# A change to a kernel

A Trainium2 kernel in raw Bass. Each change is traced through the code before it is run; then its result is given, and at the end why.

## The inputs

From the reference program:

~~~python
D_MODEL = 2048
BATCH = 1
SEQ = 256
DEPTH = 2
MIX_WIDTH = D_MODEL
HEAD_DIM = 128
ATTN_WIDTH = MIX_WIDTH // 2
N_HEADS = ATTN_WIDTH // HEAD_DIM
POOL_WIDTH = MIX_WIDTH - ATTN_WIDTH
POOL_WINDOWS = (2, 4, 8, 16)
N_POOL_GROUPS = len(POOL_WINDOWS)
POOL_GROUP = POOL_WIDTH // N_POOL_GROUPS
IN_WIDTH = 3 * ATTN_WIDTH + POOL_WIDTH
DILATED_CONFIGS = ((128, 1), (512, 4), (2048, 16))
Q_BLOCK = 64
ROPE_DIM = HEAD_DIM // 4
ROPE_THETA = 500000.0
D_FF = 4 * D_MODEL
EPS = 1e-6
NEG_BIG = -1e30
kernel_name = "hybrid_dilated_attn_multiscale_pool_encoder"
_drawn_inputs = setup_inputs
def setup_inputs(seed: int = 0) -> dict:
    key = jax.random.key(seed)
    ks = jax.random.split(key, 16)
    f32 = jnp.float32
    def gain(k, n):
        return 1.0 + 0.05 * jax.random.normal(k, (DEPTH, n), f32)
    x = jax.random.normal(ks[0], (BATCH, SEQ, D_MODEL), f32)
    positions = jnp.broadcast_to(jnp.arange(SEQ, dtype=jnp.int32), (BATCH, SEQ))
    return {
        "x": x,
        "positions": positions,
        "g_mix_pre": gain(ks[1], D_MODEL),
        "w_in": jax.random.normal(ks[2], (DEPTH, D_MODEL, IN_WIDTH), f32) * D_MODEL ** -0.5,
        "g_attn_out": gain(ks[3], ATTN_WIDTH),
        "w_pool": jax.random.normal(ks[4], (DEPTH, N_POOL_GROUPS, POOL_GROUP, POOL_GROUP), f32) * POOL_GROUP ** -0.5,
        "pool_scale": 1.0 + 0.1 * jax.random.normal(ks[5], (DEPTH, POOL_WIDTH), f32),
        "g_pool_out": gain(ks[6], POOL_WIDTH),
        "w_out": jax.random.normal(ks[7], (DEPTH, MIX_WIDTH, D_MODEL), f32) * MIX_WIDTH ** -0.5,
        "g_mix_post": gain(ks[8], D_MODEL),
        "g_ffn_pre": gain(ks[9], D_MODEL),
        "w_up": jax.random.normal(ks[10], (DEPTH, D_MODEL, D_FF), f32) * D_MODEL ** -0.5,
        "w_down": jax.random.normal(ks[11], (DEPTH, D_FF, D_MODEL), f32) * D_FF ** -0.5,
        "g_ffn_post": gain(ks[12], D_MODEL),
    }
def setup_inputs(seed=0):
    import zlib
    import numpy as np
    out = dict(_drawn_inputs(seed))
    spreads = {}
    factors = {}
    for name, (base, spread) in spreads.items():
        noise = np.random.default_rng([zlib.crc32(name.encode()), seed]).standard_normal(out[name].shape)
        drawn = base * np.exp(spread * noise) if base else spread * noise
        out[name] = __import__('jax').numpy.asarray(drawn.astype(out[name].dtype))
    for name, factor in factors.items():
        out[name] = (out[name] * factor).astype(out[name].dtype)
    return out
~~~

## The kernel

This version passes the check below. Parts that the changes do not touch are left out, as marked.

~~~python
import numpy as np
import concourse.bass as bass
from concourse import mybir
F32 = mybir.dt.float32
F32R = mybir.dt.float32r
I32 = mybir.dt.int32
ALU = mybir.AluOpType
ACT = mybir.ActivationFunctionType
AX = mybir.AxisListType
P = 128
D = 2048
SEQ = 256
# ... lines 13 to 18 left out
D_FF = 4 * D
# ... lines 20 to 23 left out
CH = 512
KT = D // P
PAIRS = 4
FF_GROUPS = D_FF // D
UNITS_A = 8
CHUNKS = D // CH
HU_B1 = 2 * UNITS_A
HU_B2 = HU_B1 + CHUNKS
HU_F = HU_B2 + CHUNKS
HU_GROUP = 4 * CHUNKS
# ... lines 34 to 36 left out
ACC_F = ACC_B2 + CHUNKS
# ... lines 38 to 50 left out
COL_X1, COL_P, COL_A, COL_POST1, COL_X2, COL_POST2 = 0, 2, 4, 6, 8, 10
# ... lines 52 to 58 left out
POST_LAYER = 14
POST_SLOT = {(1, 0, 3): 0, (1, 1, 2): 1, (1, 1, 3): 0, (0, 0, 3): 0, (0, 1, 3): 1}
LAST_LAYER = 2
EDGE = max(WINDOWS) // 2
RING = 2 * PAIRS
RAW = PAIRS
XG_SLOTS = 2
T_INIT = POST_LAYER // 2
# ... lines 67 to 72 stand in the diff
    m, e = np.frexp(v)
    return float(np.ldexp(np.trunc(np.ldexp(m, bits)), int(e) - bits))
def build(nc, x_in, positions, g_mix_pre, w_in, g_attn_out, w_pool, pool_scale, g_pool_out,
          w_out, g_mix_post, g_ffn_pre, w_up, w_down, g_ffn_post, out):
    top = [((nc.sbuf_base + 31) // 32) * 32]
    def region(nbytes):
        at = top[0]
        top[0] += (nbytes + 31) // 32 * 32
        assert top[0] <= nc.sbuf_usable_end, top[0]
        return at
    def at(name, shape, dtype, offset):
        return nc.alloc_sbuf_tensor_at(name, shape, dtype, offset=offset)
    def own(name, shape, dtype=F32):
        return at(name, shape, dtype, region(4 * int(np.prod(shape[1:]))))
    x = own("x", [P, T, D])
    raw = own("raw", [P, RAW, 2 * CH])
    w_hi = own("w_hi", [P, RING, 2 * CH], F32R)
    w_lo = own("w_lo", [P, RING, 2 * CH], F32R)
# ... lines 91 to 100 left out
    f_hi = at("f_hi", [P, KT, SEQ], F32R, r_f)
    f_lo = at("f_lo", [P, KT, SEQ], F32R, r_f + 4 * KT * SEQ)
# ... lines 103 to 110 left out
    y_sum = at("y_sum", [P, 2 * SEQ], F32, r_f + 4 * KT * SEQ + 16 * SEQ)
    r_acc = region(4 * T * D)
    acc = at("acc", [P, T, D], F32, r_acc)
    pooled_all = at("pooled_all", [P, 2 * len(WINDOWS), SEQ], F32, r_acc)
    pooled_hi = at("pooled_hi", [P, 2 * len(WINDOWS), SEQ], F32R, r_acc)
    tmp_i = at("tmp_i", [P, T, SEQ], I32, r_acc + 4 * D)
    tmp = [at(f"tmp{n}", [P, T, SEQ], F32, r_acc + 4 * D + 2048 * (n + 1)) for n in range(3)]
    r_qkv = region(4 * 6 * T * CH)
    assert r_qkv == r_acc + 4 * T * D
    proj = at("proj", [P, UNITS_A, T, CH], F32, r_acc + 4 * D)
    r_pooled = r_acc + 4 * D + 4 * 6 * T * CH
    pooled = at("pooled", [P, 2 * len(WINDOWS), SEQ], F32, r_pooled)
    pooled_lo = at("pooled_lo", [P, 2 * len(WINDOWS), SEQ], F32R, r_pooled)
    junk = at("junk", [P, CH], F32, r_qkv + 4 * T * CH)
    h_f = at("h_f", [P, T, 4, P], F32, r_qkv + 8 * T * CH)
    act_f = at("act_f", [P, T, CH], F32, r_qkv)
    r_post = region(4 * D)
    post_row = at("post_row", [P, D], F32, r_post)
    w_pool_s = at("w_pool_s", [P, len(WINDOWS) * 2, GROUP], F32, r_post)
# ... lines 130 to 135 stand in the diff
    rows_mix = at("rows_mix", [2 * KT, P], F32, r_f)
    rows_others = at("rows_others", [5 * KT, P], F32, r_f + 4 * P)
    gains_d = own("gains_d", [P, 2, DEPTH + 1, KT])
    gains_half = own("gains_half", [P, 3, DEPTH + 1, KT // 2])
    gain = own("gain", [P, G_LAYER])
    cos_t = own("cos_t", [P, T, ROPE // 2])
    sin_t = own("sin_t", [P, T, ROPE // 2])
# ... lines 143 to 146 left out
    rstd = own("rstd", [P, 12])
# ... lines 148 to 158 left out
    acc_pair = [nc.alloc_psum_tensor(f"acc_pair{t}", [P, 2, CH], F32) for t in range(T)]
    acc_bank = [pair[:, 0, :] for pair in acc_pair]
    s_bank = [pair[:, 1, :] for pair in acc_pair]
    t_bank = [nc.alloc_psum_tensor(f"t_bank{n}", [P, CH], F32) for n in range(2)]
    o_bank = nc.alloc_psum_tensor("o_bank", [P, CH], F32)
    ssa_bank = nc.alloc_psum_tensor("ssa_bank", [P, CH], F32)
    sem = nc.alloc_semaphore
    gains_loaded, others_loaded, pos_loaded = (sem("gains_loaded"), sem("others_loaded"),
                                               sem("pos_loaded"))
    ones_made, warm_done = sem("ones_made"), sem("warm_done")
    x_loaded = [sem(f"x_loaded{n}") for n in range(2 * CHUNKS)]
    raw_loaded = [sem(f"raw_loaded{p}") for p in range(RAW)]
    raw_used, h_f_ready = sem("raw_used"), sem("h_f_ready")
    pool_w_loaded = sem("pool_w_loaded")
    post_row_loaded = sem("post_row_loaded")
    stored = sem("stored")
    hi_made, lo_made, w_used = sem("hi_made"), sem("lo_made"), sem("w_used")
    acc_done = sem("acc_done")
    acc_free = [sem(f"acc_free{t}") for t in range(T)]
    tb_done = [sem(f"tb_done{n}") for n in range(2)]
    tb_free = [sem(f"tb_free{n}") for n in range(2)]
    x_ready, xg_ready = sem("x_ready"), sem("xg_ready")
    st_hi, st_lo = sem("st_hi"), sem("st_lo")
    h_hi_made, h_lo_made = sem("h_hi_made"), sem("h_lo_made")
    sq_done, mean_ready, rstd_ready = sem("sq_done"), sem("mean_ready"), sem("rstd_ready")
# ... lines 184 to 189 stand in the diff
    ident_made, table_step, count_ready, bias_ready = (sem("ident_made"), sem("table_step"),
                                                      sem("count_ready"), sem("bias_ready"))
    angle_ready, rope_table_ready = sem("angle_ready"), sem("rope_table_ready")
    row_done, row_ready = sem("row_done"), sem("row_ready")
    pooled_made, pooled_hi_made = sem("pooled_made"), sem("pooled_hi_made")
    wp_hi_made = sem("wp_hi_made")
    u_step, pooled_ready, y_done = sem("u_step"), sem("pooled_ready"), sem("y_done")
    y_squared, y_hi_made, y_lo_made = sem("y_squared"), sem("y_hi_made"), sem("y_lo_made")
    y_summed, ssy_done = sem("y_summed"), sem("ssy_done")
    rope_step = sem("rope_step")
    qk_hi_made = sem("qk_hi_made")
    s_done, score_ready, max_ready = sem("s_done"), sem("score_ready"), sem("max_ready")
    exp_done, rden_ready, prob_ready = sem("exp_done"), sem("rden_ready"), sem("prob_ready")
    o_done, o_squared, o_summed = sem("o_done"), sem("o_squared"), sem("o_summed")
    ssa_done = sem("ssa_done")
    def h_cols(t):
        return slice(t * P, (t + 1) * P)
    def c_cols(c):
        return slice(c * CH, (c + 1) * CH)
    def halves(row):
        return row.rearrange("p (a n) -> p a n", a=2)
    def in_turn(row):
        return row.rearrange("p (a n) -> p n a", a=2)
    def put_back(row):
        return row.rearrange("p (n a) -> p a n", a=2)
    ld = bass.ds
# ... lines 216 to 221 left out
    def result_stands(eng, t, result, hu):
        if t == 0:
            eng.wait_ge(acc_done, result + 1)
        else:
            eng.wait_ge(w_used, RING + PAIRS * hu + PAIRS)
    with nc.Block() as block:
        @block.sync
        def _(sp):
            x_rows = x_in[0].rearrange("(t p) d -> t p d", p=P)
            def load_x(t, c):
                sp.dma_start(x[:, t, c_cols(c)], x_rows[t][:, c_cols(c)]
                             ).then_inc(x_loaded[t * CHUNKS + c], 16)
            def load_half(w, l, row, col, hu, which=range(PAIRS)):
                for p in which:
                    sp.wait_ge(lo_made, hu * PAIRS + p + 1)
                    src = w[ld(l, 1), ld(row + p * 2 * P, 2 * P), ld(col, CH)]
                    sp.dma_start(raw[:, p, :].rearrange("p (k c) -> p k c", k=2),
                                 src.rearrange("a (k p) c -> p (a k) c", p=P)
                                 ).then_inc(raw_loaded[p], 16)
            def load_unit(w, l, row, col, hu):
                load_half(w, l, row, col, hu)
                load_half(w, l, row + HALF_W, col, hu + 1)
            def load_post_row(g, l):
                src = g[ld(l, 1), :].to_broadcast([P, D])
                sp.dma_start(post_row[:, :], src).then_inc(post_row_loaded, 16)
            def load_wide(l, g, j, hu):
# ... lines 248 to 254 stand in the diff
                hu = l * HU_LAYER + HU_F + g * HU_GROUP
                with sp.Fori(0, CHUNKS) as u:
                    load_unit(w_up, l, 0, g * D + u * CH, hu + u * 2)
                load_wide(l, g, 0, hu + 2 * CHUNKS)
                if not last:
                    load_wide(l, g, 1, hu + 2 * CHUNKS + PAIR_HALVES)
                    return
                with sp.Fori(2, CHUNKS) as c:
                    load_unit(w_down, l, g * D, c * CH, hu + 2 * CHUNKS + c * 2)
# ... lines 264 to 274 left out
            sp.wait_ge(raw_used, 1)
# ... lines 276 to 285 left out
            for l in range(DEPTH):
# ... lines 287 to 290 left out
                sp.wait_ge(acc_done, l * ACC_LAYER + 1)
                sp.wait_ge(post_ready, T_INIT + l * POST_LAYER)
                if l > 0:
                    sp.wait_ge(last_ready, l * LAST_LAYER)
                sp.dma_start(w_pool_s[:, :, :],
                             w_pool[ld(l, 1)].rearrange("a g (c p) d -> p (a g c) d", p=P)
                             ).then_inc(pool_w_loaded, 16)
                load_unit(w_in, l, 0, 3 * HALF_W + CH, hu + 4)
                with sp.Fori(1, 6) as u:
                    load_unit(w_in, l, 0, u * CH, hu + 4 + u * 2)
                sp.wait_ge(pooled_ready, l * 8 + 8)
                load_post_row(g_mix_post, l)
                with sp.Fori(0, CHUNKS) as c:
                    load_half(w_out, l, HALF_W, c * CH, hu + HU_B1 + c)
                with sp.Fori(0, CHUNKS) as c:
# ... lines 306 to 314 stand in the diff
                for c in range(CHUNKS):
                    sp.wait_ge(x_ready, 16 * DEPTH + t * CHUNKS + c + 1)
                    sp.dma_start(out_rows[t][:, c_cols(c)], x[:, t, c_cols(c)]).then_inc(stored, 16)
            sp.wait_ge(stored, 16 * T * CHUNKS)
        @block.tensor
        def _(pe):
            def pair(t, p, hu, half, hi, lo, k0, bank, first, last, result):
                slot = half * PAIRS + p
                begin, end = first and p == 0, last and p == PAIRS - 1
                if begin:
                    pe.wait_ge(acc_free[t], result + 1)
                if t == 0:
                    pe.wait_ge(lo_made, hu * PAIRS + p + 1 + RAW)
                for k in range(2):
                    kt = k0 + 2 * p + k
                    xh, xl = hi[:, kt, h_cols(t)], lo[:, kt, h_cols(t)]
                    wh = in_turn(w_hi[:, slot, c_cols(k)])
                    wl = in_turn(w_lo[:, slot, c_cols(k)])
                    pe.matmul(bank[:, :], xh, wh, start=begin and k == 0, stop=False)
                    pe.matmul(bank[:, :], xh, wl, start=False, stop=False)
                    mm = pe.matmul(bank[:, :], xl, wh, start=False, stop=end and k == 1)
                if t == 1:
                    mm.then_inc(w_used, 1)
                elif end:
                    mm.then_inc(acc_done, 1)
# ... lines 340 to 347 left out
            def turned_unit(hu, result, before=None):
                for n in range(4):
                    b, half = n % 2, n // 2
                    if half == 0:
                        pe.wait_ge(acc_free[b], result + 1)
                    for p in range(PAIRS):
                        slot = half * PAIRS + p
                        if before is not None:
                            before(n, p)
                        if b == 0:
                            pe.wait_ge(lo_made, (hu + half) * PAIRS + p + 1 + RAW)
# ... lines 359 to 364 left out
                        for m, k, col in places:
                            x_hi = h_both[:, 2 * slot + k, 0, :]
                            mm = pe.matmul(acc_pair[b][:, m, 0:SEQ], w_lo[:, slot, col:col + P],
                                           x_hi.rearrange("p (a n) -> p n a", a=2),
                                           start=False, stop=(slot, k) == (7, 1))
                        if b == 1:
                            mm.then_inc(w_used, 1)
                    if (b, half) == (0, 1):
                        mm.then_inc(acc_done, 1)
# ... lines 374 to 417 left out
            def first_slot(t, k):
                mm = pe.matmul(acc_bank[t][:, :], h_f[:, t, k, :], in_turn(raw[:, 0, c_cols(k)]),
# ... lines 420 to 451 left out
            for l in range(DEPTH):
# ... lines 453 to 457 left out
                def spread_rstd(n, p):
                    if (n, p) == (0, 2):
                        pe.wait_ge(rstd_ready, T + l * RS_LAYER + RS_X1 + T)
                        for t in range(T):
                            mm = pe.matmul(o_bank[:, h_cols(t)],
# ... lines 463 to 469 left out
                def pool_out(g):
# ... lines 471 to 473 left out
                    for m in range(2):
                        for ct in range(2):
                            out_m = s_bank[g % 2][:, m * SEQ:(m + 1) * SEQ]
                            wh, wl = (part[:, 2 * g + ct, m * P:(m + 1) * P] for part in (wp_hi, wp_lo))
# ... lines 478 to 480 left out
                            mm = pe.matmul(out_m, wh, pl, start=False, stop=ct == 1)
                    mm.then_inc(y_done, 1)
                def sum_y():
                    pe.wait_ge(y_summed, l * 4 + 4)
                    for t in range(T):
                        for m in range(2):
                            mm = pe.matmul(ssa_bank[:, T + t:T + t + 1],
# ... lines 488 to 503 left out
                def scores(c):
                    for e in range(2):
# ... lines 506 to 510 left out
                        for t in range(T):
# ... lines 512 to 516 left out
                            mm = pe.matmul(out_t, ql, kh, start=False, stop=True)
# ... lines 518 to 529 left out
                def mix_values(c):
                    if c == 0:
                        for t in range(T):
                            pe.wait_ge(acc_free[t], a0 + 8 + 1)
# ... lines 534 to 536 left out
                    for e in range(2):
                        h = 2 * c + e
                        pe.wait_ge(tb_free[e], l * 8 + 2 * c + 2)
                        for kt in range(T):
                            mm = pe.matmul(o_bank[:, e * SEQ:(e + 1) * SEQ],
                                           proj[:, 6 + h // 4, kt, h_cols(h % 4)],
                                           probs_t[:, e, kt, :], start=kt == 0, stop=kt == 1)
                    mm.then_inc(o_done, 1)
# ... lines 545 to 574 left out
                for c0 in range(0, CHUNKS, 2):
                    for t in range(T):
                        for c in (c0, c0 + 1):
                            for p in range(PAIRS):
# ... lines 579 to 585 left out
                                if (c, t, p) == (0, 0, 0):
                                    pe.wait_ge(o_summed, l * 4 + 4)
                                    for tt in range(T):
                                        for e in range(2):
                                            o = e * SEQ + tt * P
                                            mm = pe.matmul(ssa_bank[:, tt:tt + 1],
                                                           o_sqsum[:, o:o + P], ones[:, :],
                                                           start=e == 0, stop=e == 1)
                                    mm.then_inc(ssa_done, 1)
                                if (c, t, p) == (2, 1, 3):
                                    h_turns(l, 1, (0, 1))
                                if (c, t) == (3, 1) and p in (1, 2):
                                    h_turns(l, 1, (p + 1,))
                def turn_f(t):
                    pe.wait_ge(f_ready, l * 32 + t + 1)
                    for j in range(4):
# ... lines 602 to 626 stand in the diff
                                    mm.then_inc(acc_done, 1)
                                elif i == SLOTS - 1:
                                    mm.then_inc(third_done, 1)
                def group(g, first, last):
                    hu = hu0 + HU_F + g * HU_GROUP
                    r = a0 + ACC_F + g * (2 * CHUNKS)
                    if first:
# ... lines 634 to 637 left out
                                turn_f(0)
                        unit(hu, r, h_hi, h_lo, up_first, True)
                        def up_second(n, p):
                            if (n, p) == (1, 2):
                                turn_f(1)
                        turned_unit(hu + 2, r + 1, up_second)
                    with pe.Fori(2 if first else 0, CHUNKS) as u:
# ... lines 645 to 650 stand in the diff
                        unit(hu + HU_GROUP - 4, r + 2 * CHUNKS - 2, f_hi, f_lo)
                        unit(hu + HU_GROUP - 2, r + 2 * CHUNKS - 1, f_hi, f_lo, down_last, True)
                    else:
                        down_wide(g, 1, hu + 2 * CHUNKS + PAIR_HALVES, r + CHUNKS + 2)
                group(0, True, False)
                with pe.Fori(1, FF_GROUPS - 1) as g:
                    group(g, False, False)
                group(FF_GROUPS - 1, False, True)
        @block.scalar
        def _(act):
            def split_hi(hu, half, which=range(PAIRS)):
                for p in which:
                    act.wait_ge(raw_loaded[p], hu * 16 + 16)
                    act.wait_ge(w_used, hu * PAIRS + p + 1)
                    act.copy(w_hi[:, half * PAIRS + p, :], raw[:, p, :]).then_inc(hi_made, 1)
            def h_hi_pair(bank, g, dst):
# ... lines 667 to 671 left out
            def stationary_hi(i, dst, slot, k):
                act.wait_ge(xg_ready, i + 1)
                act.copy(dst, xg[:, slot, :].rearrange("p (k n) -> p k n", k=k)).then_inc(st_hi, 1)
# ... lines 675 to 691 left out
            def activate(l, t):
                result_stands(act, t, l * ACC_LAYER + ACC_F, l * HU_LAYER + HU_F + 1)
                act.activation(halves(act_f[:, t, :]), put_back(acc_bank[t]), ACT.Relu
                               ).then_inc(acc_free[t], 1)
                act.wait_ge(acc_free[t], 1 + l * ACC_LAYER + ACC_F + 1)
# ... lines 697 to 708 left out
            def take_proj(l, u, t):
                act.wait_ge(rstd_ready, T + l * RS_LAYER + RS_X1 + t + 1)
                result_stands(act, t, l * ACC_LAYER + u, l * HU_LAYER + u * 2 + 1)
                act.mul(halves(proj_out(u, t)), put_back(acc_bank[t]), rstd[:, COL_X1 + t:COL_X1 + t + 1]
                        ).then_inc(acc_free[t], 1)
# ... lines 714 to 751 left out
            for l in range(DEPTH):
# ... lines 753 to 840 left out
                def take_mix(t, c):
                    act.wait_ge(rstd_ready, T + l * RS_LAYER + RS_P + 1)
                    result_stands(act, t, a0 + ACC_B1 + c, hu0 + HU_B1 + c)
                    act.mul(halves(acc[:, t, c_cols(c)]), put_back(acc_bank[t]),
                            rstd[:, COL_P + t:COL_P + t + 1]).then_inc(acc_free[t], 1)
                for c in range(CHUNKS):
# ... lines 847 to 851 left out
                    act.activation(o_sq[:, :], o_bank[:, :], ACT.Square).then_inc(o_squared, 1)
# ... lines 853 to 864 left out
                def post_square(base, n, result, t, c):
                    act.wait_ge(acc_free[t], 1 + result + 1)
                    act.wait_ge(sq_done, l * SQ_LAYER + base + n)
                    act.activation(junk[:, :], acc[:, t, ld(c * CH, CH)], ACT.Square,
                                   accum_out=ss_post[:, t, ld(c, 1)]).then_inc(sq_done, 1)
# ... lines 870 to 877 left out
                hu_f = hu0 + HU_F
# ... lines 879 to 887 left out
                split_hi(hu_f + 1, 1, (0,))
                def f_chunk_hi(t):
                    act.wait_ge(tb_done[t], l * TB_LAYER + TB_F + 1)
                    act.copy(f_out(f_hi, 0, t), t_bank[t][:, :].rearrange("p (k n) -> p k n", k=4)
                             ).then_inc(fhi_made, 1)
                def turned_hi(g, u, b):
                    act.wait_ge(f_ready, l * 32 + g * 8 + u * 2 + b + 1)
# ... lines 895 to 904 stand in the diff
                    if first:
                        h_first_unit(l, 1, hu)
                        split_hi(hu + 2, 0)
                        f_chunk_hi(0)
                        split_hi(hu + 3, 1, (0, 1, 2))
                        activate(l, 1)
                        split_hi(hu + 3, 1, (3,))
                        f_chunk_hi(1)
                        for u in range(1, CHUNKS):
                            if u > 1:
# ... lines 915 to 926 stand in the diff
                            post_square(SQ_F, ff_order(t, c), r + c, t, c)
                    c = 2
                    split_hi(hu + 8 + c * 2 + 2, 0)
                    post_square(SQ_F, c * 2, r + c, 0, c)
                    split_hi(hu + 8 + c * 2 + 3, 1)
                    post_square(SQ_F, c * 2 + 1, r + c, 1, c)
                    c = CHUNKS - 1
                    post_square(SQ_F, 2 * c, r + c, 0, c)
                    if l < DEPTH - 1:
                        split_hi(hu + HU_GROUP, 0, (0, 1, 2))
                        act.wait_ge(gain_ready, 4 + 2 * l + 2)
                        h_chunks(l + 1, 0, (0, 1))
                        split_hi(hu + HU_GROUP, 0, (3,))
                        h_chunks(l + 1, 0, (2,))
                    post_square(SQ_F, 2 * c + 1, r + c, 1, c)
                    if l < DEPTH - 1:
                        split_hi(hu + HU_GROUP + 1, 1, (0,))
# ... lines 944 to 950 left out
        def _(dve):
            def split_lo(hu, half, which=range(PAIRS)):
                for p in which:
                    dve.wait_ge(hi_made, hu * PAIRS + p + 1)
                    slot = half * PAIRS + p
                    dve.tensor_tensor(w_lo[:, slot, :], raw[:, p, :],
                                      w_hi[:, slot, :].bitcast(F32), ALU.subtract
                                      ).then_inc(lo_made, 1)
# ... lines 959 to 968 left out
            def add_posts(l, h, which):
                for i in which:
# ... lines 971 to 973 left out
                    part = acc[:, t, c_cols(c)]
                    if (h, t, c) in POST_SLOT:
                        part = xg[:, POST_SLOT[h, t, c], :]
                    if (t, c) == (0, CHUNKS - 1):
                        dve.wait_ge(last_ready, l * LAST_LAYER + h)
                    elif (l, i) == (DEPTH, 2 * CHUNKS - 1):
                        dve.wait_ge(last_ready, l * LAST_LAYER + 1)
                    else:
                        dve.wait_ge(post_ready, l * POST_LAYER + h * T_INIT
                                    + post_order(h, t, c) + 1)
                    dve.scalar_tensor_tensor(x[:, t, c_cols(c)], part,
                                             rstd[:, col:col + 1], x[:, t, c_cols(c)],
                                             ALU.mult, ALU.add).then_inc(x_ready, 1)
            def last_gain(l, h, t, result):
                c = CHUNKS - 1
                dve.wait_ge(post_row_loaded, l * 32 + 16 * (2 - h))
                dve.wait_ge(acc_free[t], 1 + result + 1)
                dve.tensor_tensor(xg[:, POST_SLOT[h, t, c], :], acc[:, t, c_cols(c)],
                                  post_row[:, c_cols(c)], ALU.mult).then_inc(last_ready, 1)
            def h_chunks(l, h, which):
                for i in which:
                    t, c = i // CHUNKS, i % CHUNKS
                    g = (G_MIX, G_FFN)[h] + 4 * c
                    for n in range(2):
                        dve.wait_ge(h_hi_made, h_pair(l, h, i) + 2)
                        for j in (2 * n, 2 * n + 1):
                            lo = dve.scalar_tensor_tensor(
# ... lines 1001 to 1005 left out
            def squares(l, which):
                for c in which:
# ... lines 1008 to 1013 left out
                    part = x[:, 1, c_cols(c)]
# ... lines 1015 to 1059 left out
            def h_chunk(t, c):
                for n in range(2):
                    dve.wait_ge(h_hi_made, 2 * (2 * c + t) + 2)
                    for j in (2 * n, 2 * n + 1):
                        g = G_MIX + 4 * c + j
                        lo = dve.scalar_tensor_tensor(
# ... lines 1066 to 1120 left out
            for l in range(DEPTH):
# ... lines 1122 to 1151 left out
                def pool_rows(g):
# ... lines 1153 to 1166 left out
                    part = pooled_all[:, 2 * g:2 * g + 2, :]
# ... lines 1168 to 1223 left out
                def y_rest(g):
                    dve.wait_ge(y_hi_made, l * 4 + g + 1)
                    for m in range(2):
                        col = G_POOL + 2 * g + m
                        lo = dve.scalar_tensor_tensor(
# ... lines 1229 to 1301 left out
                def mixed(t, c):
                    result_stands(dve, t, a0 + ACC_B2 + c, hu0 + HU_B2 + c)
                    dst = halves(acc[:, t, c_cols(c)])
# ... lines 1305 to 1312 left out
                dve.tensor_scalar(mean_sq[:, COL_A:COL_A + 2], ssa_bank[:, 0:2],
                                  1.0 / HALF_W, EPS, ALU.mult, ALU.add).then_inc(mean_ready, 1)
# ... lines 1315 to 1336 left out
                def f_chunk_lo(t):
                    dve.wait_ge(fhi_made, l * 32 + t + 1)
                    dve.tensor_tensor(f_out(f_lo, 0, t),
                                      t_bank[t][:, :].rearrange("p (k n) -> p k n", k=4),
                                      f_out(f_hi, 0, t).bitcast(F32), ALU.subtract
                                      ).then_inc(flo_made, 1)
                def turned_square(g, u, b):
# ... lines 1344 to 1346 left out
                    dve.tensor_reduce(act_f[:, b, :].rearrange("p (k a n) -> p k a n", k=2, a=2),
                                      acc_pair[b][:, :, :].rearrange("p k (s n a) -> p k a n s",
                                                                     s=2, a=2),
                                      AX.X, ALU.add).then_inc(acc_free[b], 1)
                    dve.wait_ge(acc_free[b], 1 + a0 + ACC_F + g * 8 + u + 1)
                    dve.scalar_tensor_tensor(z, z, 0.0, z, ALU.max, ALU.mult
                                             ).then_inc(f_ready, 1)
                def turned_lo(g, u, b):
                    dve.wait_ge(fhi_made, l * 32 + g * 8 + u * 2 + b + 1)
                    dve.tensor_tensor(f_part(f_lo, u, b),
                                      act_f[:, b, :].rearrange("p (k n) -> p k n", k=2),
                                      f_part(f_hi, u, b).bitcast(F32), ALU.subtract
                                      ).then_inc(flo_made, 1)
                def down_sum(g, c, t, first, bank):
                    dst = halves(acc[:, t, ld(c * CH, CH)])
                    over_mean = rstd[:, COL_X2 + t:COL_X2 + t + 1]
                    if first:
                        dve.tensor_scalar(dst, put_back(bank), over_mean, None, ALU.mult
                                          ).then_inc(acc_free[t], 1)
                    else:
                        dve.scalar_tensor_tensor(dst, put_back(bank), over_mean, dst,
                                                 ALU.mult, ALU.add).then_inc(acc_free[t], 1)
                def narrow_sum(g, c, t):
                    result_stands(dve, t, a0 + ACC_F + g * 8 + CHUNKS + c,
                                  hu0 + HU_F + g * HU_GROUP + 2 * CHUNKS + c * 2 + 1)
                    down_sum(g, c, t, False, acc_bank[t])
                def wide_sums(g, j, first):
                    result = a0 + ACC_F + g * 8 + CHUNKS + 2 * j
                    hu = hu0 + HU_F + g * HU_GROUP + 2 * CHUNKS + PAIR_HALVES * j
                    for t in range(T):
                        for c in range(2):
                            if t == 0:
                                dve.wait_ge(acc_done, result + c + 1)
                            elif c == 0:
                                dve.wait_ge(third_done, wide_done(l, g, j))
# ... lines 1382 to 1407 stand in the diff
                        f_chunk_lo(0)
                        split_lo(hu + 3, 1)
                        f_chunk_lo(1)
# ... lines 1411 to 1421 stand in the diff
                    c = 2
                    split_lo(hu + 8 + c * 2 + 2, 0)
                    narrow_sum(g, c, 0)
                    split_lo(hu + 8 + c * 2 + 3, 1, (0, 1))
                    narrow_sum(g, c, 1)
                    split_lo(hu + 8 + c * 2 + 3, 1, (2, 3))
                    c = CHUNKS - 1
                    for src, at_col in ((gains_d, G_MIX), (gains_half, G_ATTN)):
                        n = src.shape[1] * src.shape[3]
                        dve.tensor_copy(gain[:, at_col:at_col + n],
                                        src[:, :, ld(l + 1, 1), :].rearrange("p y a k -> p (y a) k")
# ... lines 1433 to 1455 left out
        def _(pool):
            def stationary_lo(i, hi, lo, slot, k):
                pool.wait_ge(st_hi, i + 1)
                pool.tensor_tensor(lo, xg[:, slot, :].rearrange("p (k n) -> p k n", k=k),
                                   hi.bitcast(F32), ALU.subtract).then_inc(st_lo, 1)
# ... lines 1461 to 1468 left out
            def post_gain(l, h, t, c):
                pool.wait_ge(sq_done, l * SQ_LAYER + (SQ_F, SQ_B2)[h]
                             + (ff_order, mix_order)[h](t, c) + 1)
                part = acc[:, t, c_cols(c)]
                pool.tensor_tensor(part, part, post_row[:, c_cols(c)], ALU.mult
                                   ).then_inc(post_ready, 1)
            def side_gain(h, t, c, result):
                pool.wait_ge(acc_free[t], 1 + result + 1)
                pool.tensor_tensor(xg[:, POST_SLOT[h, t, c], :], acc[:, t, c_cols(c)],
                                   post_row[:, c_cols(c)], ALU.mult).then_inc(post_ready, 1)
            pool.sem_inc(st_lo, XG_SLOTS)
            pool.sem_inc(rstd_ready, T)
            pool.sem_inc(post_ready, T_INIT)
# ... lines 1482 to 1493 left out
            def rope_tables():
# ... lines 1495 to 1507 left out
                for unit in (2.0 ** 20, 2.0 ** 9):
# ... lines 1509 to 1513 left out
                    part = whole - round(whole)
# ... lines 1515 to 1621 left out
~~~

## The check

Each version is built for the chip and then run in the instruction-level simulator with its race detector on. The run must end, and the outputs must be finite and agree with the reference within bounds. A version can fail by a data race, a semaphore race, a deadlock, NaN or inf, wrong values, a read of memory that it has not written, or a refusal by the build. The simulator fills memory that was never written with NaN and refuses most reads of bytes that still belong to an earlier tile. The race detector takes semaphore waits and drains, with what follows from them, as order. Queue order serves between TensorE's matmuls and transposes, except in the row-tile case below; on another engine it does not order a compute instruction's write after an earlier compute instruction's read, whatever the distance. It also counts as data races, when nothing orders them, two engines on one PSUM bank and 32-partition quadrant, reads included; two matmuls from different row tiles of one tiling mode into one bank and quadrant; and two Pool instructions in which different Q7 cores both read or both write the same 16 partitions, the cores being counted from each operand's start partition. A wait on an engine's compute instruction covers its earlier compute instructions. Most reads of SBUF or PSUM bytes last written under another tensor's name are refused, padding included.

## Change 1, to the kernel above

~~~diff
--- before.py
+++ after.py
@@ -67,6 +67,10 @@
 SLOTS = 2 * RING
 PAIR_HALVES = SLOTS // PAIRS
 WIDE_LAYER = 2 * FF_GROUPS - 1
+SEVEN_AT = (0, RING)
+K_ORDER = ((4, 5, 0, 1, 2, 3, 8, 9, 6, 7, 10, 11, 12, 13, 14, 15), tuple(range(2 * RING)))
+def seven_no(l, g, n):
+    return (l * FF_GROUPS + g) * len(SEVEN_AT) + n
 def wide_done(l, g, j):
     return l * WIDE_LAYER + g * 2 + j + 1
 def trunc_bits(v, bits):
@@ -130,6 +134,14 @@
     r_xg = region(4 * XG_SLOTS * CH)
     xg = at("xg", [P, XG_SLOTS, CH], F32, r_xg)
     rope_tmp = at("rope_tmp", [P, 4, 4, 4, ROPE // 2], F32, r_xg)
+    q_sum = at("q_sum", [P, 4, CH], F32, r_post)
+    t_hi = at("t_hi", [P, 3, CH], F32R, r_qkv + 12 * CH)
+    t_sum = at("t_sum", [P, 3, CH], F32, r_qkv + 24 * CH)
+    t_lo = at("t_lo", [P, 3, CH], F32R, r_qkv + 24 * CH)
+    s_hi = [at("s_hi0", [P, 4, P], F32R, r_qkv + 36 * CH), at("s_hi1", [P, 4, P], F32R, r_qkv + 44 * CH)]
+    r_s = (r_qkv + 40 * CH, r_xg)
+    s_sum = [at(f"s_sum{n}", [P, 4, P], F32, r_s[n]) for n in range(2)]
+    s_lo = [at(f"s_lo{n}", [P, 4, P], F32R, r_s[n]) for n in range(2)]
     ident = own("ident", [P, P])
     bias = own("bias", [P, T, SEQ])
     over_count = own("over_count", [P, len(WINDOWS), SEQ])
@@ -184,6 +196,10 @@
     x_squared = sem("x_squared")
     post_ready, last_ready = sem("post_ready"), sem("last_ready")
     third_done = sem("third_done")
+    s_step, s_hi_made, s_lo_made = sem("s_step"), sem("s_hi_made"), sem("s_lo_made")
+    t_step, t_third = sem("t_step"), sem("t_third")
+    t_hi_made, t_lo_made, t_used = sem("t_hi_made"), sem("t_lo_made"), sem("t_used")
+    p_free, q_step = sem("p_free"), sem("q_step")
     f_ready, fhi_made, flo_made = sem("f_ready"), sem("fhi_made"), sem("flo_made")
     setup_done, gains_turned, gains_ready, gain_ready = (sem("setup_done"), sem("gains_turned"),
                                                          sem("gains_ready"), sem("gain_ready"))
@@ -248,7 +264,7 @@
                 for i in range(SLOTS):
                     p = i % PAIRS
                     sp.wait_ge(lo_made, (hu + i // PAIRS) * PAIRS + p + 1)
-                    src = w_down[ld(l, 1), ld(g * D + i * P, P), ld(j * 2 * CH, 2 * CH)]
+                    src = w_down[ld(l, 1), ld(g * D + K_ORDER[j][i] * P, P), ld(j * 2 * CH, 2 * CH)]
                     sp.dma_start(raw[:, p, :], src.rearrange("a p c -> p (a c)")
                                  ).then_inc(raw_loaded[p], 16)
             def load_group(l, g, last=False):
@@ -306,9 +322,6 @@
                     load_half(w_out, l, 0, c * CH, hu + HU_B2 + c)
                 with sp.Fori(0, FF_GROUPS - 1) as g:
                     load_group(l, g)
-                sp.wait_ge(post_ready, T_INIT + l * POST_LAYER + POST_LAYER // 2)
-                sp.wait_ge(last_ready, l * LAST_LAYER + 1)
-                load_post_row(g_ffn_post, l)
                 load_group(l, FF_GROUPS - 1, True)
             out_rows = out[0].rearrange("(t p) d -> t p d", p=P)
             for t in range(T):
@@ -602,25 +615,60 @@
                         tr = pe.transpose(t_bank[t][:, h_cols(j)], act_f[:, t, h_cols(j)],
                                           ident[:, :])
                     tr.then_inc(tb_done[t], 1)
+                def three(bank, xh, xl, wh, wl, start, stop):
+                    pe.matmul(bank, xh, in_turn(wh), start=start, stop=False)
+                    pe.matmul(bank, xh, in_turn(wl), start=False, stop=False)
+                    return pe.matmul(bank, xl, in_turn(wh), start=False, stop=stop)
+                def seven(g, n, hu, result):
+                    i = SEVEN_AT[n]
+                    no, s0, s1 = seven_no(l, g, n), i % RING, i % RING + 1
+                    k0, k1 = K_ORDER[0][i], K_ORDER[0][i + 1]
+                    first, last = n == 0, n == len(SEVEN_AT) - 1
+                    left, right = c_cols(0), c_cols(1)
+                    early, late = h_cols(0), h_cols(1)
+                    sh, sl = s_hi[n], s_lo[n]
+                    pe.wait_ge(flo_made, l * 32 + g * 8 + k1 // 2 + 1)
+                    pe.wait_ge(s_lo_made, no + 1)
+                    pe.wait_ge(lo_made, (hu + i // PAIRS) * PAIRS + 2 + RAW)
+                    pe.wait_ge(t_lo_made, no + 1)
+                    if first and not (isinstance(g, int) and l + g == 0):
+                        pe.wait_ge(p_free, 4 * (l * FF_GROUPS + g))
+                    three(t_bank[1][:, :], sh[:, 0, :], sl[:, 0, :], t_hi[:, 0, :], t_lo[:, 0, :],
+                          first, last)
+                    three(o_bank[:, :], sh[:, 1, :], sl[:, 1, :], t_hi[:, 1, :], t_lo[:, 1, :],
+                          first, last)
+                    three(ssa_bank[:, :], sh[:, 2, :], sl[:, 2, :], w_hi[:, s0, right],
+                          w_lo[:, s0, right], first, last)
+                    three(t_bank[0][:, :], f_hi[:, k0, early], f_lo[:, k0, early], w_hi[:, s0, left],
+                          w_lo[:, s0, left], first, last).then_inc(w_used, 1)
+                    if first:
+                        pe.wait_ge(acc_free[0], result + 1)
+                    three(acc_pair[0][:, 0, :], f_hi[:, k1, early], f_lo[:, k1, early],
+                          w_hi[:, s1, left], w_lo[:, s1, left], first, False)
+                    three(acc_pair[0][:, 1, :], sh[:, 3, :], sl[:, 3, :], w_hi[:, s1, right],
+                          w_lo[:, s1, right], first, False).then_inc(w_used, 1)
+                    if first:
+                        pe.wait_ge(acc_free[1], result + 1)
+                    three(acc_pair[1][:, 0, :], f_hi[:, k1, late], f_lo[:, k1, late],
+                          t_hi[:, 2, :], t_lo[:, 2, :], first, False).then_inc(t_used, 1)
                 def down_wide(g, j, hu, result):
                     for i in range(SLOTS):
-                        slot = i % RING
+                        slot, kt = i % RING, K_ORDER[j][i]
+                        if j == 0 and i in SEVEN_AT:
+                            seven(g, SEVEN_AT.index(i), hu, result)
+                        if j == 0 and i - i % 2 in SEVEN_AT:
+                            continue
                         pe.wait_ge(lo_made, (hu + i // PAIRS) * PAIRS + i % PAIRS + 1 + RAW)
                         if j == 0:
-                            pe.wait_ge(flo_made, l * 32 + g * 8 + i // 2 + 1)
+                            pe.wait_ge(flo_made, l * 32 + g * 8 + kt // 2 + 1)
                         for t in range(T):
-                            xh, xl = f_hi[:, i, h_cols(t)], f_lo[:, i, h_cols(t)]
                             for c in range(2):
-                                if i == 0 and j == 0 and c == 0:
-                                    pe.wait_ge(acc_free[t], result + 1)
-                                if i == 0 and j == 1:
+                                if i == 0:
                                     pe.wait_ge(acc_free[t], result + c)
-                                bank = acc_pair[t][:, c, :]
-                                wh = in_turn(w_hi[:, slot, c_cols(c)])
-                                wl = in_turn(w_lo[:, slot, c_cols(c)])
-                                pe.matmul(bank, xh, wh, start=i == 0, stop=False)
-                                pe.matmul(bank, xh, wl, start=False, stop=False)
-                                mm = pe.matmul(bank, xl, wh, start=False, stop=i == SLOTS - 1)
+                                begin = i == 0 if j else i == 2 and (t, c) == (1, 1)
+                                mm = three(acc_pair[t][:, c, :], f_hi[:, kt, h_cols(t)],
+                                           f_lo[:, kt, h_cols(t)], w_hi[:, slot, c_cols(c)],
+                                           w_lo[:, slot, c_cols(c)], begin, i == SLOTS - 1)
                                 if (t, c) == (1, 1):
                                     mm.then_inc(w_used, 1)
                                 elif i == SLOTS - 1 and t == 0:
@@ -645,6 +693,7 @@
                         turned_unit(hu + u * 2, r + u)
                     def down_last(n, p):
                         if (n, p) in ((2, 3), (3, 2), (3, 3)) and l < DEPTH - 1:
+                            pe.wait_ge(p_free, 4 * FF_GROUPS * (l + 1))
                             h_turns(l + 1, 0, (0, 1) if n == 2 else (p,))
                     down_wide(g, 0, hu + 2 * CHUNKS, r + CHUNKS)
                     if last:
@@ -895,10 +944,31 @@
                     act.copy(f_part(f_hi, u, b),
                              act_f[:, b, :].rearrange("p (k n) -> p k n", k=2)
                              ).then_inc(fhi_made, 1)
+                def s_rest(g, n):
+                    act.wait_ge(s_step, 4 * seven_no(l, g, n) + 4)
+                    act.copy(s_hi[n][:, :, :], s_sum[n][:, :, :]).then_inc(s_hi_made, 1)
+                def seven_hi(g, n, hu):
+                    act.wait_ge(t_third, seven_no(l, g, n) + 1)
+                    split_hi(hu, 0, (0, 1))
+                    act.wait_ge(t_step, 3 * seven_no(l, g, n) + 3)
+                    act.copy(t_hi[:, :, :], t_sum[:, :, :]).then_inc(t_hi_made, 1)
+                    split_hi(hu, 0, (2, 3))
                 def turned_unit(g, u, hu):
-                    split_hi(hu + 2, 0)
+                    if u == CHUNKS - 1:
+                        seven_hi(g, 0, hu + 2)
+                    elif u == 2:
+                        split_hi(hu + 2, 0, (0, 1))
+                        s_rest(g, 1)
+                        split_hi(hu + 2, 0, (2, 3))
+                    else:
+                        split_hi(hu + 2, 0)
                     turned_hi(g, u, 0)
-                    split_hi(hu + 3, 1)
+                    if u == 1:
+                        split_hi(hu + 3, 1, (0, 1))
+                        s_rest(g, 0)
+                        split_hi(hu + 3, 1, (2, 3))
+                    else:
+                        split_hi(hu + 3, 1)
                     turned_hi(g, u, 1)
                 def group(g, first, last):
                     hu = hu0 + HU_F + g * HU_GROUP
@@ -915,12 +985,16 @@
                                 h_squares(l, 1, u - 2)
                             turned_unit(g, u, hu + u * 2)
                     else:
-                        with act.Fori(0, CHUNKS) as u:
+                        for u in range(CHUNKS):
                             turned_unit(g, u, hu + u * 2)
-                    for n in range(PAIR_HALVES if last else 2 * PAIR_HALVES):
+                    seven_hi(g, 1, hu + 10)
+                    for n in range(1, PAIR_HALVES if last else 2 * PAIR_HALVES):
                         split_hi(hu + 8 + n + 2, n % 2)
                     if not last:
                         return
+                    act.wait_ge(q_step, 8 * (l + 1))
+                    act.dma_start(post_row[:, :], g_ffn_post[ld(l, 1), :].to_broadcast([P, D])
+                                  ).then_inc(post_row_loaded, 16)
                     r = a0 + ACC_F + g * 8 + CHUNKS
                     for c in range(2):
                         for t in range(T):
@@ -1382,26 +1456,115 @@
                             else:
                                 dve.wait_ge(w_used, RING + PAIRS * (hu + PAIR_HALVES))
                             down_sum(g, 2 * j + c, t, first, acc_pair[t][:, c, :])
-                def wide_pair(g, j, first):
+                def s_sums(g, n):
+                    no = 4 * seven_no(l, g, n)
+                    z = act_f[:, n, :].rearrange("p (k n) -> p k n", k=2)
+                    out = s_sum[n]
+                    dve.tensor_tensor(out[:, 0, :], z[:, 0, h_cols(1)], z[:, 1, h_cols(1)], ALU.add
+                                      ).then_inc(s_step, 1)
+                    dve.tensor_tensor(out[:, 2, :], z[:, 0, h_cols(0)], z[:, 0, h_cols(1)],
+                                      ALU.subtract).then_inc(s_step, 1)
+                    dve.wait_ge(s_step, no + 2)
+                    dve.tensor_tensor(out[:, 1, :], out[:, 0, :], z[:, 0, h_cols(0)], ALU.subtract
+                                      ).then_inc(s_step, 1)
+                    dve.wait_ge(s_step, no + 3)
+                    dve.tensor_tensor(out[:, 3, :], z[:, 1, h_cols(0)], out[:, 1, :], ALU.subtract
+                                      ).then_inc(s_step, 1)
+                def s_rest(g, n):
+                    dve.wait_ge(s_hi_made, seven_no(l, g, n) + 1)
+                    dve.tensor_tensor(s_lo[n][:, :, :], s_sum[n][:, :, :],
+                                      s_hi[n][:, :, :].bitcast(F32), ALU.subtract
+                                      ).then_inc(s_lo_made, 1)
+                def seven_lo(g, n, hu):
+                    no = seven_no(l, g, n)
+                    top_l, top_r = raw[:, 0, c_cols(0)], raw[:, 0, c_cols(1)]
+                    low_l, low_r = raw[:, 1, c_cols(0)], raw[:, 1, c_cols(1)]
+                    if not (isinstance(g, int) and l + g + n == 0):
+                        dve.wait_ge(t_used, no)
+                    dve.wait_ge(raw_loaded[0], hu * 16 + 16)
+                    dve.tensor_tensor(t_sum[:, 0, :], top_r, top_l, ALU.subtract
+                                      ).then_inc(t_step, 1)
+                    dve.wait_ge(raw_loaded[1], hu * 16 + 16)
+                    dve.tensor_tensor(top_r, low_r, top_r, ALU.subtract).then_inc(t_third, 1)
+                    dve.wait_ge(t_step, 3 * no + 1)
+                    dve.tensor_tensor(t_sum[:, 1, :], low_r, t_sum[:, 0, :], ALU.subtract
+                                      ).then_inc(t_step, 1)
+                    dve.wait_ge(t_step, 3 * no + 2)
+                    dve.tensor_tensor(t_sum[:, 2, :], low_l, t_sum[:, 1, :], ALU.subtract
+                                      ).then_inc(t_step, 1)
+                    split_lo(hu, 0, (0, 1))
+                    dve.wait_ge(t_hi_made, no + 1)
+                    dve.tensor_tensor(t_lo[:, :, :], t_sum[:, :, :], t_hi[:, :, :].bitcast(F32),
+                                      ALU.subtract).then_inc(t_lo_made, 1)
+                    split_lo(hu, 0, (2, 3))
+                def p_sums(g, first):
+                    dve.wait_ge(w_used, RING + PAIRS * (hu0 + HU_F + g * HU_GROUP + 10) + 1)
+                    for k, bank in enumerate((t_bank[0], t_bank[1], o_bank, ssa_bank)):
+                        dst = halves(q_sum[:, k, :])
+                        if first:
+                            dve.tensor_copy(dst, put_back(bank[:, :])).then_inc(p_free, 1)
+                        else:
+                            dve.tensor_tensor(dst, put_back(bank[:, :]), dst, ALU.add
+                                              ).then_inc(p_free, 1)
+                def combine():
+                    q1, q5, q6, q7 = (q_sum[:, k, :] for k in range(4))
+                    dve.wait_ge(p_free, 4 * FF_GROUPS * (l + 1))
+                    def into(t, c, part):
+                        dst = acc[:, t, c_cols(c)]
+                        dve.scalar_tensor_tensor(dst, part, rstd[:, COL_X2 + t:COL_X2 + t + 1], dst,
+                                                 ALU.mult, ALU.add).then_inc(q_step, 1)
+                    dve.tensor_tensor(q6, q6, q1, ALU.add).then_inc(q_step, 1)
+                    into(0, 0, q1)
+                    dve.wait_ge(q_step, 8 * l + 1)
+                    dve.tensor_tensor(q7, q7, q6, ALU.add).then_inc(q_step, 1)
+                    dve.tensor_tensor(q6, q6, q5, ALU.add).then_inc(q_step, 1)
+                    dve.wait_ge(q_step, 8 * l + 4)
+                    into(1, 0, q7)
+                    dve.tensor_tensor(q5, q5, q7, ALU.add).then_inc(q_step, 1)
+                    into(0, 1, q6)
+                    dve.wait_ge(q_step, 8 * l + 6)
+                    into(1, 1, q5)
+                    dve.wait_ge(q_step, 8 * l + 8)
+                def wide_pair(g, j, first, last=False):
                     hu = hu0 + HU_F + g * HU_GROUP + 2 * CHUNKS + PAIR_HALVES * j
-                    for n in range(PAIR_HALVES - 1):
-                        split_lo(hu + n + 2, n % 2)
+                    if j == 0:
+                        seven_lo(g, 1, hu + 2)
+                        split_lo(hu + 3, 1)
+                        split_lo(hu + 4, 0, (0, 1))
+                        p_sums(g, first)
+                        split_lo(hu + 4, 0, (2, 3))
+                        if last:
+                            combine()
+                    else:
+                        for n in range(PAIR_HALVES - 1):
+                            split_lo(hu + n + 2, n % 2)
                     split_lo(hu + PAIR_HALVES + 1, 1, (0, 1))
                     wide_sums(g, j, first)
                     split_lo(hu + PAIR_HALVES + 1, 1, (2, 3))
                 def group(g, first, last):
                     hu = hu0 + HU_F + g * HU_GROUP
                     def turned_unit(u):
-                        split_lo(hu + u * 2 + 2, 0)
+                        if u == CHUNKS - 1:
+                            seven_lo(g, 0, hu + u * 2 + 2)
+                        else:
+                            split_lo(hu + u * 2 + 2, 0)
+                        if u == 2:
+                            s_rest(g, 1)
                         if first and u > 1:
                             mean_x(l, 1, u - 2)
                         turned_square(g, u, 0)
                         split_lo(hu + u * 2 + 3, 1, (0,))
                         turned_lo(g, u, 0)
+                        if u == 1:
+                            s_sums(g, 0)
                         split_lo(hu + u * 2 + 3, 1, (1, 2))
+                        if u == 1:
+                            s_rest(g, 0)
                         turned_square(g, u, 1)
                         split_lo(hu + u * 2 + 3, 1, (3,))
                         turned_lo(g, u, 1)
+                        if u == 1:
+                            s_sums(g, 1)
                     if first:
                         h_first_unit(l, 1, hu)
                         split_lo(hu + 2, 0)
@@ -1411,11 +1574,11 @@
                         for u in range(1, CHUNKS):
                             turned_unit(u)
                     else:
-                        with dve.Fori(0, CHUNKS) as u:
+                        for u in range(CHUNKS):
                             turned_unit(u)
                     if first:
                         dve.wait_ge(rstd_ready, T + l * RS_LAYER + RS_X2 + T)
-                    wide_pair(g, 0, first)
+                    wide_pair(g, 0, first, last)
                     if not last:
                         wide_pair(g, 1, first)
                         return
~~~

### Trace

1. The hunks in order.
 - Constants: `SEVEN_AT = (0, 8)`, `K_ORDER`, `seven_no`.
 - Tensors: `q_sum` on `r_post`; `t_hi`, `t_sum`/`t_lo`, `s_hi`, `s_sum`/`s_lo` in `r_qkv`; one `s_sum` on `r_xg`.
 - Ten semaphores.
 - SP: `w_down` rows are permuted for j = 0; the `g_ffn_post` load is removed.
 - PE: `three`, `seven`, and a rewritten `down_wide` using `t_bank`, `o_bank` and `ssa_bank`; a `p_free` wait in `down_last`.
 - ACT: `s_rest`, `seven_hi`, unrolled units, the `post_row` DMA.
 - DVE: `s_sums`, `s_rest`, `seven_lo`, `p_sums`, `combine`, a new `wide_pair`, unrolled units.

2. Layout. With CH = 512, `r_qkv` holds 24576 B = 48·CH. `act_f` takes 0..8 CH, `junk` 8..12, `t_hi` 12..24, `t_sum`/`t_lo` 24..36, `s_hi0` 36..40, `s_sum0`/`s_lo0` 40..44, `s_hi1` 44..48. They are disjoint and end exactly at the region's end. `q_sum` is 8192 B, equal to `4 * D`. `s_sum1` is 2048 B, `xg` slot 0. No new space is taken. `t_lo` and `s_lo` are written in place over the sums, and PE reads them under the name that wrote them. Closed.

3. Is the algebra right? With A11, A12 = early k0, k1 and A21, A22 = late k0, k1, `s_sum` holds S1 = A21+A22 (0), S2 = S1−A11 (1), S3 = A11−A21 (2), S4 = A12−S2 (3). T1 = B12−B11, T2 = B22−T1, T3 = B22−B12 in place over `top_r`, and `t_sum[2]` = B21−T2. The products are P5 in `t_bank[1]`, P6 in `o_bank`, P7 in `ssa_bank`, P1 in `t_bank[0]`; P2, P3 and the signed P4 go straight into `acc_pair`. `combine` forms U2 = P6+P1, U3 = P7+U2, U4 = U2+P5 and U3+P5, and adds P1, U4, U3, U3+P5 to (0,0), (0,1), (1,0), (1,1). This is Winograd's form. Both `q_sum` and `acc` parts get the factor `COL_X2`. Closed.

4. Which k does `act_f` hold at u = 1? b = 0 gives k 4, 5 and b = 1 gives 6, 7. `K_ORDER[0]` has 4, 5 at i = 0, 1 and 6, 7 at i = 8, 9. The SP load uses the same order. The bank (1,1) gets nothing from `seven`; its start comes at `i == 2 and (t, c) == (1, 1)`. Closed.

5. Counts. `seven` gives two `w_used` increments for two slots and the other slots one each: 16 in all. `p_sums` waits for `RING + PAIRS*(...+10) + 1`, the first slot of i = 8, whose increment sits on the last of the four P products. `t_used` is one per seven; before number `no`, DVE waits `t_used >= no`. `t_step` gives 3 per seven, `s_step` 4, `p_free` 4 per group, `q_step` 8 per layer. All agree.

6. Can the waits close a cycle? At u = 1, ACT splits p = 0, 1, then waits `s_step` 4. DVE needs only p = 0 and `turned_lo` before `s_sums(g, 0)`, so it gets there. DVE then splits (1, 2); ACT makes p = 2 after its `s_rest`. At u = 2, ACT waits `s_step` 8, given at the end of DVE's u = 1. For the second seven, DVE waits for `t_used` 1, which PE gives in `seven` 0 after turned unit 3; DVE's part of unit 3 is already issued. At `p_sums`, halves through (0, 1) of wide half 4 need only w_used of slots 8 and 9. No cycle.

7. Banks and other engines' memory. `seven` first writes the P banks at group 0; `flo_made` covers the reads of `t_bank` in `f_chunk_lo`. Later groups wait `p_free`. `h_turns` in `down_last` waits `p_free` 16(l+1). The other uses of `o_bank` and `ssa_bank` shown come before the x that the FFN reads. `q_sum` overwrites `post_row`: DVE's `add_posts` waits `post_ready` and `last_ready` for all mix parts first. ACT's DMA waits `q_step` 8(l+1), after all reads of `q_sum`. The layer's two `post_row_loaded` increments, from SP and then ACT, are thereby ordered. Closed.

8. Same-engine order on DVE, in `seven_lo`. The first operation is `dve.tensor_tensor(t_sum[:, 0, :], top_r, top_l, ALU.subtract)`, which reads `raw[:, 0, 512:1024]` and increments `t_step`. Next come `dve.wait_ge(raw_loaded[1], hu * 16 + 16)` and `dve.tensor_tensor(top_r, low_r, top_r, ALU.subtract)`, which writes `raw[:, 0, 512:1024]`. Does that wait order the write after the first read? `raw_loaded[1]` comes from an SP DMA issued after `lo_made` of an earlier split of p = 1; that predates the first operation. The wait `t_step >= 3*no + 1` stands only after the write. By the check's rule, queue order on DVE does not order a write after an earlier read, whatever the distance. The pair is unordered at l = 0, g = 0, n = 0, and in each later seven.

9. Could another edge order it? The waits before the first operation, `t_used` and `raw_loaded[0]`, say nothing about its completion. `t_third` is incremented by the writer itself. There is no drain. The Trainium skill's Vector page says the DRAIN between DVE operations is a start gap and not a data-visibility fence, so it gives no semaphore edge for the detector. The suspicion stands.

10. `combine`, the same test. After `wait_ge(q_step, 8*l + 1)`, `dve.tensor_tensor(q7, q7, q6, ALU.add)` reads q6, and the next line `dve.tensor_tensor(q6, q6, q5, ALU.add)` writes q6. The wait for 8l+4 comes after both. This is a second write after an unwaited read, met later, in the last group. The write of q5 is safe: 8l+4 covers its earlier reader.

11. `s_sums`: operation 2 writes row 2 and operation 1 row 0, which are disjoint, and each dependent one waits. The reads of `act_f` are followed by DVE's `s_rest`, which waits `s_hi_made`, itself after `s_step`, before `turned_square` at u = 2. That is ordered. ACT's copy of `raw[0]` waits `t_third`, so it sees T3 complete.

12. Weighing. Values, counts, space and progress hold on the printed lines. The fault met first is the in-place write of `top_r` after the unwaited read in `seven_lo`, at u = 3 of group 0, layer 0. It depends on no timing, since no edge exists. The q6 pair in `combine` follows it. The forecast is a data race on `raw`, reported on DVE against itself.

Verdict before the run: it fails with a data race (chance of passing: 12 in 100).

### Result

The version passed the check. It also gave the right result on a Trainium2 chip.

## Why change 1 passed

A near version deadlocked:

~~~text
DeadlockException: Deadlock detected!
simulate(): machine quiescent with 55 timeline(s) still parked — deadlock:
  core 0 I-10074: parked on SemWait { wait: SyncWait { sync_type: semaphore, id: 145, ant_name: Some("s_step"), wait_mode: sem_ge_imm, wait_value: Some(4), wait_reg: None }, receive_overhead_ns: 8 }
  core 0 I-13275: parked on SemWait { wait: SyncWait { sync_type: semaphore, id: 122, ant_name: Some("hi_made"), wait_mode: sem_ge_imm, wait_value: Some(117), wait_reg: None }, receive_overhead_ns: 7 }
[cut]
~~~

From that version to this one:

~~~diff
--- before.py
+++ after.py
@@ -957,13 +957,18 @@
                     if u == CHUNKS - 1:
                         seven_hi(g, 0, hu + 2)
+                    elif u == 2:
+                        split_hi(hu + 2, 0, (0, 1))
+                        s_rest(g, 1)
+                        split_hi(hu + 2, 0, (2, 3))
                     else:
                         split_hi(hu + 2, 0)
                     turned_hi(g, u, 0)
                     if u == 1:
+                        split_hi(hu + 3, 1, (0, 1))
                         s_rest(g, 0)
-                    split_hi(hu + 3, 1)
+                        split_hi(hu + 3, 1, (2, 3))
+                    else:
+                        split_hi(hu + 3, 1)
                     turned_hi(g, u, 1)
-                    if u == 1:
-                        s_rest(g, 1)
                 def group(g, first, last):
                     hu = hu0 + HU_F + g * HU_GROUP
@@ -1514,5 +1519,5 @@
                     dve.tensor_tensor(q7, q7, q6, ALU.add).then_inc(q_step, 1)
                     dve.tensor_tensor(q6, q6, q5, ALU.add).then_inc(q_step, 1)
-                    dve.wait_ge(q_step, 8 * l + 3)
+                    dve.wait_ge(q_step, 8 * l + 4)
                     into(1, 0, q7)
                     dve.tensor_tensor(q5, q5, q7, ALU.add).then_inc(q_step, 1)
~~~

The place most easily broken is the hand-over between the two engines in turned unit 1. ACT's `s_rest` waits `s_step` 4, which DVE gives in `s_sums(g, 0)`. Before that, DVE must pass `split_lo(hu + u * 2 + 3, 1, (0,))`, which waits `hi_made`.

In this version ACT runs `split_hi(hu + 3, 1, (0, 1))` before `s_rest(g, 0)`, so the pass that DVE needs is already made.

The near version put `s_rest(g, 0)` ahead of the whole `split_hi(hu + 3, 1)`. Its message fits exactly. `HU_F` is 24, so at l = 0, g = 0, u = 1 the half is 24 + 2 + 3 = 29, and p = 0 needs `hi_made` 29·4 + 1 = 117. I-13275 is parked on that value and I-10074 on `s_step` 4. That they are DVE and ACT is read from the code; the message does not name the engines. The deciding rule comes from the code: ACT and DVE each run in order, so the sum's producer must not need a split queued behind its consumer.

At unit 2, `s_rest(g, 1)` waits `s_step` 8, which DVE gives at the end of unit 1, and every split for that is already queued on ACT.

The trace in hindsight. Steps 8 to 10 and 12 went wrong. Step 8 held that `dve.tensor_tensor(top_r, low_r, top_r, ALU.subtract)` races with the preceding read of `top_r`; step 10 held the same for `q6`. Both sites stand in the version that passed, so neither is a reported race.

The lack of a semaphore edge was read correctly. The step from there to a certain report took the check's sentence on a write after an earlier read literally, and the result disagrees with it at these sites. In both, the two instructions are adjacent compute operations on DVE, and the writer also reads the bytes it overwrites. Which of these exempts them is not shown; no run separates them.

Step 9 cited the DRAIN warning, but the Trainium skill measures it for a read after a write. The same page says the next operation does not start until the pipe empties, but adds that an operation that is not held starts earlier, so the page does not settle a write after a read either way. The printed code showed that distinction: every read after a write in `seven_lo` has its wait.

Step 6 closed the real deadlock risk correctly.

To carry over. When a copy that waits for another engine's sums is placed among paired splits, list what the producer must pass before it gives them, and check that the consumer has queued all of it first. Keep an in-place write right behind a read on VectorE apart from the measured stale read after a write, and do not call it a certain race.
